# A change to a kernel

A Trainium2 kernel in Tile. Each change is traced through the code before it is run; then its result is given, and at the end why.

## The inputs

From the reference program:

~~~python
D_MODEL = 2048
BATCH = 1
SEQ = 256
DEPTH = 2
CONV_DIM = D_MODEL // 2
CONV_WIDTH = 31
NSA_HEADS = 16
NSA_HEAD_DIM = 64
NSA_KV_HEADS = 4
NSA_GROUP = NSA_HEADS // NSA_KV_HEADS
N_BRANCH = 3
CMP_LEN = 32
CMP_STRIDE = 16
CMP_HIDDEN = 2 * NSA_HEAD_DIM
SEL_LEN = 64
SEL_TOPK = 16
WINDOW = 512
Q_BLOCK = 128
FORCE_BONUS = 1e3
NEG_INF = -1e30
POOL_WINDOWS = (2, 4, 8, 16)
POOL_GROUPS = len(POOL_WINDOWS)
POOL_DIM = D_MODEL // POOL_GROUPS
D_FF = 4 * D_MODEL
EPS = 1e-6
Q_COLS = NSA_HEADS * NSA_HEAD_DIM
KV_COLS = NSA_KV_HEADS * NSA_HEAD_DIM
GATE_COLS = NSA_HEADS * N_BRANCH
IN_COLS = 2 * CONV_DIM + Q_COLS + 2 * N_BRANCH * KV_COLS + GATE_COLS
N_EVEN = (DEPTH + 1) // 2
N_ODD = DEPTH // 2
kernel_name = "hybrid_conv_nsa_pool_block"
_drawn_inputs = setup_inputs
def setup_inputs(seed: int = 0) -> dict:
    key = jax.random.key(seed)
    ks = jax.random.split(key, 24)
    nrm = lambda k, shape, s: jax.random.normal(k, shape, jnp.float32) * s
    dh = NSA_HEAD_DIM
    return {
        "x": nrm(ks[0], (BATCH, SEQ, D_MODEL), 1.0),
        "mix_norm": 1.0 + nrm(ks[1], (DEPTH, D_MODEL), 0.02),
        "mlp_norm": 1.0 + nrm(ks[2], (DEPTH, D_MODEL), 0.02),
        "w_mlp_in": nrm(ks[3], (DEPTH, D_MODEL, D_FF), D_MODEL ** -0.5),
        "w_mlp_out": nrm(ks[4], (DEPTH, D_FF, D_MODEL), D_FF ** -0.5),
        "w_in": nrm(ks[5], (N_EVEN, D_MODEL, IN_COLS), D_MODEL ** -0.5),
        "w_out": nrm(ks[6], (N_EVEN, D_MODEL, D_MODEL), D_MODEL ** -0.5),
        "conv_w": nrm(ks[7], (N_EVEN, CONV_WIDTH, CONV_DIM), CONV_WIDTH ** -0.5),
        "conv_b": nrm(ks[8], (N_EVEN, CONV_DIM), 0.01),
        "conv_ln_g": 1.0 + nrm(ks[9], (N_EVEN, CONV_DIM), 0.02),
        "conv_ln_b": nrm(ks[10], (N_EVEN, CONV_DIM), 0.01),
        "cmp_pos_k": nrm(ks[11], (N_EVEN, CMP_LEN, dh), 0.1),
        "cmp_pos_v": nrm(ks[12], (N_EVEN, CMP_LEN, dh), 0.1),
        "cmp_k_w1": nrm(ks[13], (N_EVEN, CMP_LEN * dh, CMP_HIDDEN), (CMP_LEN * dh) ** -0.5),
        "cmp_k_w2": nrm(ks[14], (N_EVEN, CMP_HIDDEN, dh), CMP_HIDDEN ** -0.5),
        "cmp_v_w1": nrm(ks[15], (N_EVEN, CMP_LEN * dh, CMP_HIDDEN), (CMP_LEN * dh) ** -0.5),
        "cmp_v_w2": nrm(ks[16], (N_EVEN, CMP_HIDDEN, dh), CMP_HIDDEN ** -0.5),
        "pool_w": nrm(ks[17], (N_ODD, POOL_GROUPS, POOL_DIM, POOL_DIM), POOL_DIM ** -0.5),
        "pool_scale": 1.0 + nrm(ks[18], (N_ODD, D_MODEL), 0.02),
        "final_norm": 1.0 + nrm(ks[19], (D_MODEL,), 0.02),
    }
def setup_inputs(seed=0):
    import zlib
    import numpy as np
    out = dict(_drawn_inputs(seed))
    spreads = {}
    factors = {'mix_norm': 3.814,
     'conv_b': 20.045,
     'conv_ln_g': 22.73,
     'conv_ln_b': 52.198,
     'cmp_pos_k': 8.0,
     'pool_scale': 17.466,
     'final_norm': 8.496,
     'mlp_norm': 7.187,
     'cmp_pos_v': 7.582}
    for name, (base, spread) in spreads.items():
        noise = np.random.default_rng([zlib.crc32(name.encode()), seed]).standard_normal(out[name].shape)
        drawn = base * np.exp(spread * noise) if base else spread * noise
        out[name] = __import__('jax').numpy.asarray(drawn.astype(out[name].dtype))
    for name, factor in factors.items():
        out[name] = (out[name] * factor).astype(out[name].dtype)
    return out
~~~

## The kernel

This version passes the check below. Parts that the changes do not touch are left out, as marked.

~~~python
from contextlib import ExitStack
import numpy as np
import concourse.bass as bass
import concourse.tile as tile
from concourse import mybir
from concourse._compat import with_exitstack
F32 = mybir.dt.float32
F32R = mybir.dt.float32r
AF = mybir.ActivationFunctionType
ALU = mybir.AluOpType
AX = mybir.AxisListType.X
PSUM = bass.MemoryType.PSUM
P = 128
S = 256
D = 2048
FF = 8192
KT = D // P
CONV = 1024
CW = 31
HEADS = 16
DH = 64
NCMP = 15
EPS = 1e-6
NEG = -1e30
AHEAD_DMA = 2
AHEAD_SPLIT = 2
RAW_BUFS = 3
PLAIN = 3
WARM = 4
RATE_GLU, RATE_KV, RATE_Q, RATE_O = 1.5, 1.3, 2.2, 1.5
W_BUFS = 3
O_ORDER = ((0, 0), (1, 0), (0, 1), (1, 1), (2, 0), (2, 1), (3, 0), (3, 1))
V_MIX0, V_MIX1, V_MLP0, V_MLP1, V_CB, V_LNG, V_LNB, V_PK, V_PV, V_PS, V_GF = 0, 16, 32, 48, 64, 72, 80, 88, 104, 120, 136
POOL_W = (2, 4, 8, 16)
class Weights:
    def __init__(self, tc, nc, pool, src, n):
        self.nc, self.pool, self.src, self.n = nc, pool, src, n
        self.raw, self.parts = {}, {}
        self.loaded = self.split = self.used = 0
        self.done, self.cut, self.lead, self.work = 0.0, 2, 0, self.pieces()
    def load(self, pieces=1):
        t = self.pool.tile([P, D], F32, tag="raw", bufs=RAW_BUFS, name="wraw")
        n = D // pieces
        for i in range(pieces):
            self.nc.sync.dma_start(t[:, i * n:(i + 1) * n], self.src[self.loaded, :, i * n:(i + 1) * n])
            yield
        self.raw[self.loaded] = t
        self.loaded += 1
    def load_to(self, k):
        while self.loaded <= min(k, self.n - 1):
            for _ in self.load():
                pass
    def pieces(self):
        nc = self.nc
        while self.split < self.n:
            if self.split >= PLAIN:
                raw = self.raw.pop(self.split)
                hi = self.pool.tile([P, D], F32R, tag="whi", bufs=W_BUFS, name="whi")
                lo = self.pool.tile([P, D], F32R, tag="wlo", bufs=W_BUFS, name="wlo")
# ... lines 60 to 73 left out
    def advance(self, k):
        while self.split < self.n and self.split + self.done < k:
            next(self.work)
    def quarter(self, q):
        self.advance(self.used + AHEAD_SPLIT - 1 + (q + 1) / 4)
    def next(self, k=4):
        u = self.used
        self.used += 1
        self.load_to(u + AHEAD_SPLIT + AHEAD_DMA)
        self.advance(u + AHEAD_SPLIT + self.lead)
        parts = (self.raw.pop(u),) if u < PLAIN else self.parts.pop(u)
        return [t.rearrange("p (k f) -> p k f", k=k) for t in parts]
@with_exitstack
def trunk(ctx: ExitStack, tc: tile.TileContext, a: dict, out: bass.AP, dump: dict | None = None):
# ... lines 88 to 90 left out
    const = ctx.enter_context(tc.tile_pool(name="const", bufs=1, side="left"))
    wpool = ctx.enter_context(tc.tile_pool(name="wpool", bufs=1, side="left"))
    act = ctx.enter_context(tc.tile_pool(name="act", bufs=1, side="left"))
    mm = nc.tensor.matmul
    W = Weights(tc, nc, wpool, a["ws"], a["ws"].shape[0])
    xraw = act.tile([P, KT, S], F32, tag="xr", bufs=1, name="xraw")
    vec = const.tile([P, a["vec"].shape[1]], F32, name="vec")
# ... lines 98 to 105 left out
    ident = const.tile([P, P], F32, name="ident")
    nc.scalar.dma_start(ident, a["ident"])
    identr = const.tile([P, P], F32R, name="identr")
    neg_half = const.tile([P, 2], F32, name="neg_half")
    nc.vector.memset(neg_half, -0.5)
    onesm = const.tile([P, P], F32, name="onesm")
    nc.vector.memset(onesm, 1.0 / CONV)
    def rms(ss, scale=1.0 / D):
        ms = const.tile([P, 2], F32, tag="ms", bufs=2, name="ms")
        nc.vector.tensor_scalar(ms, ss, scale, EPS, op0=ALU.mult, op1=ALU.add)
        r = const.tile([P, 2], F32, tag="r", bufs=2, name="r")
        nc.gpsimd.tensor_tensor(r, ms, neg_half, op=ALU.pow)
        return r
    def transpose(out, src):
        n = src.shape[0]
        nc.tensor.transpose(out, src, ident[0:n, 0:n])
    def split_evac(hi, lo, src):
        nc.scalar.activation(hi, src, AF.Copy)
        nc.vector.tensor_sub(lo, src, hi.bitcast(F32))
    xT = [None] * 4
    x = None
    def split_x_tile(dt, g0):
        if dt % 4 == 0:
            xT[dt // 4] = act.tile([P, 4, 512], F32R, tag="xT", bufs=4, name="xT")
        t, g = xT[dt // 4][:, dt % 4], vec[:, g0 + dt:g0 + dt + 1]
        nc.scalar.activation(t[:, 0:256], x[:, dt], AF.Copy, scale=g)
        nc.vector.scalar_tensor_tensor(t[:, 256:512], x[:, dt], g, t[:, 0:256].bitcast(F32),
                                       op0=ALU.mult, op1=ALU.subtract)
    with ExitStack() as mx:
        mix = mx.enter_context(tc.tile_pool(name="mix", bufs=1, side="right", reuse_waits="tile"))
        ps1 = mx.enter_context(ExitStack())
        ps = ps1.enter_context(tc.tile_pool(name="ps1", bufs=1, space=PSUM, reuse_waits="tile"))
        def acc1(n=256, dt=F32):
            return ps.tile([P, 512], dt, tag="acc", bufs=8, name="acc")[:, 0:n]
        zeros = mix.tile([P, 512], F32, tag="p", bufs=3, name="zeros")
# ... lines 141 to 143 left out
        def token_sum(src, out):
            for tok in range(2):
                mm(out[:, tok:tok + 1], src[:, tok * P:(tok + 1) * P], onesm[:, 0:1], start=(tok == 0), stop=True,
                   skip_group_check=True)
        def to_rows(src, t, out):
            for tok in range(2):
                transpose(t[:, tok * P:(tok + 1) * P], src[:, tok:tok + 1].to_broadcast([P, P]))
            nc.scalar.activation(out, t, AF.Copy)
        x32 = [mix.tile([P, 8, S], F32, tag="q8", bufs=2, name="x32") for _ in range(2)]
        sqt = mix.tile([P, 2, 4, S], F32, tag="e8", bufs=1, name="sq", padded_shape=[P, 2, 5, S])
# ... lines 154 to 165 left out
        r0 = const.tile([P, 2], F32, name="r0")
        rbc = mix.tile([P, S], F32, name="rbc")
        pss = acc1(2)
        def start_steps():
            yield lambda: token_sum(sq[0][:, 0], pss)
            yield lambda: nc.vector.tensor_copy(r0, rms(pss, CONV / D))
            yield lambda: None
            yield lambda: to_rows(r0, acc1(), rbc)
        for j in range(4):
            xT[j] = act.tile([P, 4, 512], F32R, tag="xT", bufs=4, name="xT")
            split_evac(xT[j][:, :, 0:256], xT[j][:, :, 256:512], x32[j // 2][:, 4 * (j % 2):4 * (j % 2) + 4])
        cw = const.tile([P, 8, CW], F32, name="cw")
# ... lines 178 to 181 left out
        def pump(n):
            nonlocal conv, credit
            credit = min(credit + n, 1000 if n > 100 else 24)
            while conv is not None and credit >= 1:
                what = next(conv, "end")
                if what == "end":
                    conv = None
                elif what == "wait":
                    return
                credit -= 1
        def beside(q):
            W.quarter(q)
            pump(rate)
            if steps:
                steps.pop(0)()
        def unit_cols(acc):
            w = W.next(16)
            for u in range(4):
                X = xT[u]
                for k in range(4):
                    kk_ = 4 * u + k
                    st, sp = kk_ == 0, kk_ == 15
                    if len(w) == 1:
                        mm(acc, w[0][:, kk_], x32[kk_ // 8][:, kk_ % 8], start=st, stop=sp)
                    else:
                        hi, lo = w
                        mm(acc, hi[:, kk_], X[:, k, 0:256], start=st, stop=False)
                        mm(acc, hi[:, kk_], X[:, k, 256:512], start=False, stop=False)
                        mm(acc, lo[:, kk_], X[:, k, 0:256], start=False, stop=sp)
                beside(u)
        def mm3_toks(acc, X, k, hi, lo, tok, first, last):
            xh, xl = X[:, k, tok * P:(tok + 1) * P], X[:, k, 256 + tok * P:256 + (tok + 1) * P]
            mm(acc, xh, hi, start=first, stop=False)
            mm(acc, xh, lo, start=False, stop=False)
            mm(acc, xl, hi, start=False, stop=last)
        ctile = act.tile([P, 8 * 286 + 8 * 256], F32, tag="xr", bufs=1, name="ctile")
# ... lines 218 to 221 left out
        csum = mix.tile([P, S], F32, name="csum")
# ... lines 223 to 243 left out
        def glu(ct, acc):
            sg = mix.tile([P, 256], F32, tag="row", bufs=4, name="sg")
            nc.vector.tensor_mul(sg, acc, rbc)
            nc.scalar.activation(sg, sg, AF.Sigmoid)
            nc.vector.tensor_mul(sg, sg, rbc)
            return sg
# ... lines 250 to 261 left out
        for i in range(2):
            t = mix.tile([P, KT, P], F32, tag="q8", bufs=2, name="w1")
            nc.gpsimd.dma_start(t, a["cmp_w1"][i])
            w1.append(t)
        w2 = const.tile([P, 2, P], F32, name="w2")
        nc.gpsimd.dma_start(w2, a["cmp_w2"])
        wgl = []
        for i in range(2):
            t = mix.tile([P, 512], F32, tag="tt", bufs=3, name="wgl")[:, 0:384]
            nc.gpsimd.dma_start(t, a["wgl"][:, i * 384:(i + 1) * 384])
            wgl.append(t.rearrange("p (k f) -> p k f", k=8))
        kk = mix.tile([P, 2, 5, 256], F32, tag="e8", bufs=1, name="kk")
        nc.gpsimd.memset(kk[:, :, 4], 0.0)
        for pr, v0 in enumerate((V_PK, V_PV)):
            nc.scalar.activation(kk[:, pr, 4, 0:32:2], vec[:, v0:v0 + 16], AF.Copy)
        def normed(acc, name):
            t = mix.tile([P, 256], F32, tag="row", bufs=4, name=name)
            nc.vector.tensor_mul(t, acc, rbc)
            return t
        for pr in range(2):
            for i in range(2):
# ... lines 283 to 285 left out
                for s in range(2):
                    src = t[64 * s:64 * s + 64]
                    nc.scalar.activation(kk[0:64, pr, 2 * i + s], src, AF.Copy)
                    nc.scalar.activation(kk[64:128, pr, 2 * i + s, 0:255], src[:, 1:256], AF.Copy)
        kk2 = mix.tile([P, 2, 2, 2, 256], F32R, name="kk2")
        klo = mix.tile([P, 2, 2, 256], F32R, name="klo")
        v = mix.tile([P, 2, 2, 256], F32, name="v")
        def keys_values(br):
            for i in range(2):
# ... lines 295 to 297 left out
                hi = mix.tile([P, 256], F32R, tag="row", bufs=4, name="khi")
                split_evac(hi, klo[:, i, br], t)
                for h in range(2):
                    for o in range(2):
                        nc.scalar.activation(kk2[64 * o:64 * o + 64, i, h, br], t[64 * h:64 * h + 64], AF.Copy)
            accs = [acc1() for _ in range(2)]
            for u in range(2):
                hi, lo = W.next(8)
                for tok in range(2):
                    for k in range(8):
                        mm3_toks(accs[tok], xT[2 * u + k // 4], k % 4, hi[:, k], lo[:, k], tok,
                                 u == 0 and k == 0, u == 1 and k == 7)
                        if k % 4 == 3:
                            beside(2 * tok + k // 4)
            for tok in range(2):
                nc.scalar.activation(v[:, br, tok], accs[tok], AF.Copy, scale=r0[:, tok:tok + 1])
        hid = mix.tile([P, 2, 4, 16], F32, name="hid")
        wg = [None]
        def hidden_steps(i):
            pc = []
            def product(k0):
                if k0 == 0:
                    pc.append(acc1(75))
                for k in range(k0, k0 + 4):
                    mm(pc[0], w1[i][:, k], kk[:, i, :, 2 * k:2 * k + 225:16], start=(k == 0), stop=(k == KT - 1))
            def silu():
                pb = const.tile([P, 1], F32, tag="pb", bufs=2, name="pb")
                nc.vector.tensor_copy(pb, pc[0][:, 60:61])
                hz = const.tile([P, 4, 15], F32, tag="hz", bufs=2, name="hz")
                nc.vector.tensor_scalar(hz.rearrange("p g n -> p (g n)"), pc[0][:, 0:60], pb, None, op0=ALU.add)
                hs = const.tile([P, 4, 15], F32, tag="hs", bufs=2, name="hs")
                nc.scalar.activation(hs, hz, AF.Sigmoid)
                nc.gpsimd.memset(hid[:, i, :, 15:16], 0.0)
                nc.vector.tensor_mul(hid[:, i, :, 0:15], hz, hs)
            return [lambda k0=k0: product(k0) for k0 in range(0, KT, 4)] + [silu]
        def split_gates():
            w = mix.tile([P, KT, P], F32R, tag="q8", bufs=2, name="wg")
            wg[0] = w
            for i in range(2):
                k = slice(8 * i, 8 * i + 8)
                nc.scalar.activation(w[:, k, 48:64], wgl[i][:, :, 0:16], AF.Copy, scale=0.0)
                split_evac(w[:, k, 0:48], w[:, k, 64:112], wgl[i])
        kcT = mix.tile([P, 2, 2, 2, 16], F32R, name="kcT")
        vb = mix.tile([P, 4, 4, 64], F32, name="vb")
        def cmp_keys():
            pc = acc1(64)
            mm(pc, w2[:, 0], hid[:, 0].rearrange("p g n -> p (g n)"), start=True, stop=True)
            kc = pc.rearrange("p (m h n) -> p m h n", m=2, h=2)
            nc.scalar.activation(kcT[:, :, :, 0], kc, AF.Copy)
            nc.scalar.activation(kcT[:, :, :, 1], kc, AF.Copy, scale=0.0)
            for half in range(2):
                b = slice(64 * half, 64 * half + 64)
                nc.vector.tensor_sub(kcT[b, :, half, 1], kc[b, :, half], kcT[b, :, half, 0].bitcast(F32))
        hv = mix.tile([P, 4, 4, 32], F32, tag="p", bufs=3, name="hv")
        nc.gpsimd.memset(hv, 0.0)
        nc.gpsimd.memset(vb, 0.0)
        def cmp_vals():
            for r in range(4):
                nc.scalar.activation(hv[:, :, r, 0:16], hid[:, 1], AF.Copy)
        def cmp_vals2():
            pc = acc1()
            for g in range(4):
                mm(pc[:, g * 64:(g + 1) * 64], hv[:, g].rearrange("p r n -> p (r n)"), w2[:, 1, 0:64],
                   start=True, stop=True)
            for r in range(4):
                nc.scalar.activation(vb[32 * r:32 * r + 32, :, r], pc[32 * r:32 * r + 32].rearrange(
                    "p (g d) -> p g d", g=4), AF.Copy)
        nop = lambda: None
        steps += [nop, nop] + hidden_steps(0) + hidden_steps(1) + [split_gates, cmp_keys,
                                                                   cmp_vals, nop, nop, cmp_vals2]
        keys_values(0)
        keys_values(1)
        assert not steps
        gates = mix.tile([P, 2, HEADS, 3], F32, name="gates")
# ... lines 372 to 376 left out
        gT = mix.tile([P, 256], F32, tag="row", bufs=4, name="gT")
        nc.scalar.activation(gT[0:112], pg, AF.Copy)
        pgt = [None]
        def gates_1():
            pgt = bank("T")[:, 0:224].rearrange("p (t c) -> p t c", t=2)
            for tok in range(2):
                transpose(pgt[:, tok], gT[0:112, tok * P:(tok + 1) * P])
            g = gates.rearrange("p t h b -> p t (h b)")
            nc.scalar.activation(g, pgt[:, :, 64:112], AF.Copy)
            nc.vector.tensor_add(g, g, pgt[:, :, 0:48])
            for tok in range(2):
                nc.scalar.activation(g[:, tok], g[:, tok], AF.Sigmoid, scale=r0[:, tok:tok + 1])
        masks = const.tile([P, P + 33], F32, name="masks")
        nc.gpsimd.dma_start(masks, a["masks"])
        cmaskr = const.tile([P, P], F32R, name="cmaskr")
        nc.scalar.activation(cmaskr, masks[:, 0:P], AF.Copy)
        valid = masks[:, P + 32:P + 33]
        madd = masks[:, P:P + 32].rearrange("p (t n) -> p t n", t=2)
        ps1.close()
        ps2 = mx.enter_context(ExitStack())
        ps = ps2.enter_context(tc.tile_pool(name="ps2", bufs=1, space=PSUM, reuse_waits="tile"))
        o_tok = mix.tile([P, 2, 1024], F32, tag="e8", bufs=1, name="o_tok")
        qT, Pt, Tt, SM, PV, PC, PP = {}, {}, {}, {}, {}, {}, {}
        def bank(tag, dt=F32):
            return ps.tile([P, 512], dt, tag=tag, bufs=2, name=tag)
        def of_step(s):
            return s // 4, s // 2 % 2, 1 - s % 2
        def scores(s):
            j, half, tok = of_step(s)
            n = P * (tok + 1)
            b = slice(64 * half, 64 * half + 64)
            S_ = bank("S")[:, 0:2 * n].rearrange("p (b k) -> p b k", b=2)
            q = qT[j][:, half, tok * P:(tok + 1) * P]
            mm(S_, q, kk2[:, j // 4, half, :, 0:n], start=True, stop=False)
            mm(S_, q[b], klo[b, j // 4, :, 0:n], start=False, stop=False)
            mm(S_[:, :, n - P:n], identr, cmaskr[:, None].to_broadcast([P, 2, P]), start=False, stop=True)
            if s % 4 == 0:
                SM[j] = const.tile([P, 2, 2, 2], F32, tag="sums", bufs=4, name="sums")
            nb = const.tile([P, 2], F32, tag="nb", bufs=3, name="nb")
            p = mix.tile([P, 2, n], F32, tag="p", bufs=3, name="p", padded_shape=[P, 2, 256])
            nc.vector.tensor_reduce(nb, S_, axis=AX, op=ALU.max, negate=True)
            nc.vector.tensor_scalar(nb, nb, r0[:, tok:tok + 1], None, op0=ALU.mult)
            for br in range(2):
                nc.scalar.activation(p[:, br], S_[:, br], AF.Exp, scale=r0[:, tok:tok + 1], bias=nb[:, br:br + 1],
                                     accum_out=SM[j][:, tok, half, br:br + 1])
            Pt[s] = p
        def transpose_p(s):
            tok = of_step(s)[2]
            n = 2 * (tok + 1)
            p = Pt.pop(s).rearrange("p b (k q) -> p (b k) q", q=P)
            tt = mix.tile([P, n, P], F32, tag="tt", bufs=3, name="tt", padded_shape=[P, 4, P])
            Tt[s] = tt
            t = bank("T")
            for i in range(n):
                transpose(t[:, i * P:(i + 1) * P], p[:, i])
            nc.scalar.activation(tt.rearrange("p b q -> p (b q)"), t[:, 0:n * P], AF.Copy)
        def values(s):
            j, half, tok = of_step(s)
            g = 2 * (j // 4) + half
            if s % 4 == 0:
                PV[j] = bank("PV").rearrange("p (t h b d) -> p t h b d", t=2, h=2, b=2)
            tt = Tt.pop(s)
            nk = tok + 1
            for br in range(2):
                for kb in range(nk):
                    mm(PV[j][:, tok, half, br], tt[:, br * nk + kb], v[:, br, kb, g * 64:(g + 1) * 64],
                       start=(s % 4 == 0 and br == 0 and kb == 0), stop=(kb == nk - 1), skip_group_check=True)
        def o_view(m, r):
            return o_tok[:, :, m * 512:(m + 1) * 512].rearrange("p t (h r d) -> p t h r d", h=2, r=4)[:, :, :, r]
        def combine(j):
            m, r = divmod(j, 4)
            w = const.tile([P, 2, 2, 2], F32, tag="w", bufs=2, name="w")
            nc.vector.reciprocal(w, SM.pop(j))
            nc.vector.tensor_mul(w, w, gates[:, :, 8 * m + r:8 * m + r + 5:4, 1:3])
            tmp = mix.tile([P, 2, 2, 2, 64], F32, tag="ln", bufs=3, name="cmb")
            nc.vector.tensor_tensor(tmp.rearrange("p t h b d -> p (t h b) d"),
                                    PV.pop(j).rearrange("p t h b d -> p (t h b) d"),
                                    w.rearrange("p t h b -> p (t h b)")[:, :, None].to_broadcast([P, 8, 64]),
                                    op=ALU.mult)
            nc.vector.tensor_add(o_view(m, r), tmp[:, :, :, 0], tmp[:, :, :, 1])
        def step(s):
            def run():
                if 0 <= s - 2 < 32:
                    transpose_p(s - 2)
                if s < 32:
                    scores(s)
                if 0 <= s - 3 < 32:
                    values(s - 3)
                if s >= 7 and s % 4 == 3:
                    combine((s - 7) // 4)
            return run
        def cmp_scores(j):
            m, r = divmod(j, 4)
            sc = bank("T")[:, 0:128].rearrange("p (t h i n) -> p t h i n", t=2, h=2, i=2)
            for tok in range(2):
                for half in range(2):
                    mm(sc[:, tok, half], qT[j][:, half, tok * P:(tok + 1) * P], kcT[:, m, half],
                       start=(tok == 0 and half == 0), stop=True, skip_group_check=True)
            if r == 0:
                PC[m] = mix.tile([P, 2, 2, 4, 16], F32, tag="scm", bufs=1, name="scm")
            lo = const.tile([P, 2, 2, 16], F32, tag="sclo", bufs=2, name="sclo")
            nc.scalar.activation(lo, sc[:, :, :, 1], AF.Copy)
            pc = PC[m][:, :, :, r]
            nc.vector.tensor_add(pc, sc[:, :, :, 0], lo)
            for tok in range(2):
                nc.vector.scalar_tensor_tensor(pc[:, tok], pc[:, tok], r0[:, tok:tok + 1],
                                               madd[:, tok, None].to_broadcast([P, 2, 16]),
                                               op0=ALU.mult, op1=ALU.add)
        def cmp_exp(m):
            PP[m] = mix.tile([P, 2, 2, 4, 32], F32, tag="pp", bufs=1, name="pp")
            nc.gpsimd.memset(PP[m], 0.0)
            cm = const.tile([P, 16], F32, tag="cm", bufs=2, name="cm")
            s3 = PC[m].rearrange("p t h r n -> p (t h r) n")
            nc.vector.tensor_reduce(cm, s3, axis=AX, op=ALU.max)
            nc.vector.tensor_tensor(s3, s3, cm[:, :, None].to_broadcast([P, 16, 16]), op=ALU.subtract)
            nc.scalar.activation(s3, s3, AF.Exp)
        def cmp_weigh(m):
            s3 = PC[m].rearrange("p t h r n -> p (t h r) n")
            sm = const.tile([P, 2, 2, 4], F32, tag="csm", bufs=2, name="csm")
            sm3 = sm.rearrange("p t h r -> p (t h r)")
            nc.vector.tensor_reduce(sm3, s3, axis=AX, op=ALU.add)
            nc.vector.reciprocal(sm3, sm3)
            for half in range(2):
                g = 2 * m + half
                nc.vector.tensor_mul(sm[:, :, half], sm[:, :, half], gates[:, :, 4 * g:4 * g + 4, 0])
            nc.vector.tensor_scalar(sm[:, 0], sm[:, 0], valid, None, op0=ALU.mult)
            pp = PP[m]
            nc.vector.tensor_tensor(pp.rearrange("p t h r n -> p (t h r) n")[:, :, 0:16], s3,
                                    sm3[:, :, None].to_broadcast([P, 16, 16]), op=ALU.mult)
            PC[m] = pp
        def cmp_transpose(m):
            t = bank("T")
            for tok in range(2):
                for half in range(2):
                    i = 2 * tok + half
                    transpose(t[:, i * P:(i + 1) * P], PC[m][:, tok, half].rearrange("p r n -> p (r n)"))
            pcT = mix.tile([P, 2, 2, P], F32, tag="ln", bufs=3, name="pcT")
            nc.scalar.activation(pcT.rearrange("p t g q -> p (t g q)"), t, AF.Copy)
            PC[m] = pcT
        def cmp_values(m):
            for half in range(2):
                g = 2 * m + half
                pv = bank("T")
                for tok in range(2):
                    mm(pv[:, tok * 256:(tok + 1) * 256], PC[m][:, tok, half], vb[:, g].rearrange("p r d -> p (r d)"),
                       start=(tok == 0), stop=True, skip_group_check=True)
                o = o_tok[:, :, g * 256:(g + 1) * 256]
                nc.vector.tensor_add(o, o, pv.rearrange("p (t d) -> p t d", t=2))
        yc = [None, None]
        ln = {}
        def ln_mean():
            pm = bank("T")[:, 0:256]
            mm(pm, onesm, csum, start=True, stop=True)
            ln["mean"] = mix.tile([P, 256], F32, tag="row", bufs=4, name="mean")
            nc.scalar.activation(ln["mean"], pm, AF.Copy)
        def ln_center(i):
            c = cacc[:, 2 * i:2 * i + 2]
            nc.vector.tensor_tensor(c, c, ln["mean"][:, None].to_broadcast([P, 2, 256]), op=ALU.subtract)
            ln[i] = mix.tile([P, 2, 256], F32, tag="ln", bufs=3, name="sq")
            nc.scalar.activation(ln[i], c, AF.Square)
        def ln_squares(i):
            sq = ln.pop(i)
            if i == 0:
                nc.vector.tensor_add(csum, sq[:, 0], sq[:, 1])
            else:
                for k in range(2):
                    nc.vector.tensor_add(csum, csum, sq[:, k])
        def ln_var():
            pv = bank("T")[:, 0:2]
            token_sum(csum, pv)
            ln["rstd"] = rms(pv, 1.0)
        def ln_rows():
            out = mix.tile([P, 256], F32, tag="row", bufs=4, name="rstd")
            to_rows(ln["rstd"], bank("T")[:, 0:256], out)
            ln["rstd"] = out
        def ln_scale(i):
            for ct in (2 * i, 2 * i + 1):
                nc.vector.scalar_tensor_tensor(cacc[:, ct], cacc[:, ct], vec[:, V_LNG + ct:V_LNG + ct + 1],
                                               ln["rstd"], op0=ALU.mult, op1=ALU.mult)
        def ln_swish(i):
            if i % 2 == 0:
                yc[i // 2] = mix.tile([P, 4, 512], F32R, tag="q8", bufs=2, name="yc")
            y = yc[i // 2]
            sg = mix.tile([P, 2, 256], F32, tag="ln", bufs=3, name="lsg")
            for k in range(2):
                ct = 2 * i + k
                nc.scalar.activation(sg[:, k], cacc[:, ct], AF.Sigmoid, bias=vec[:, V_LNB + ct:V_LNB + ct + 1])
                nc.vector.scalar_tensor_tensor(cacc[:, ct], cacc[:, ct], vec[:, V_LNB + ct:V_LNB + ct + 1],
                                               sg[:, k], op0=ALU.add, op1=ALU.mult)
            c = slice(2 * (i % 2), 2 * (i % 2) + 2)
            split_evac(y[:, c, 0:256], y[:, c, 256:512], cacc[:, 2 * i:2 * i + 2])
        both = lambda *fns: lambda: [f() for f in fns]
        one = lambda f, *a_: lambda: f(*a_)
        ln_steps = [ln_mean, nop] + [both(one(ln_center, i), one(ln_center, i + 1)) for i in (0, 2)]
        ln_steps += [both(one(ln_squares, i), one(ln_squares, i + 1)) for i in (0, 2)] + [ln_var, nop, ln_rows]
        ln_steps += [both(one(ln_scale, i), one(ln_swish, i)) for i in range(4)]
        yo = []
        def o_transposed(m, b):
            if not yo:
                yo.extend(act.tile([P, 4, 512], F32R, tag="xT", bufs=4, name="yo") for _ in range(2))
            tp = bank("T")
            for d2 in range(2):
                dt = 4 * m + 2 * b + d2
                for tok in range(2):
                    transpose(tp[:, d2 * 256 + tok * P:d2 * 256 + (tok + 1) * P], o_tok[:, tok, dt * P:(dt + 1) * P])
            split_evac(yo[m][:, 2 * b:2 * b + 2, 0:256], yo[m][:, 2 * b:2 * b + 2, 256:512],
                       tp.rearrange("p (d t) -> p d t", d=2))
        rate = RATE_Q
        steps += [gates_1]
        for j in range(8):
            if j == 7:
                steps[2] = both(steps[2], one(o_transposed, 0, 0))
                steps[3] = both(steps[3], one(o_transposed, 0, 1))
            qT[j] = mix.tile([P, 2, 256], F32R, tag="q", bufs=2, name="q")
            acc = bank("acc")[:, 0:256]
            unit_cols(acc)
            for h in range(2):
                b = slice(64 * h, 64 * h + 64)
                nc.scalar.activation(qT[j][b, h], acc[b], AF.Copy, scale=DH ** -0.5)
            for h in range(2):
                b, o = slice(64 * h, 64 * h + 64), slice(64 - 64 * h, 128 - 64 * h)
                nc.vector.scalar_tensor_tensor(qT[j][o, h], acc[b], DH ** -0.5, qT[j][b, h].bitcast(F32),
                                               op0=ALU.mult, op1=ALU.subtract)
            new = [step(4 * j + i) for i in range(4)]
            new[1] = both(new[1], one(cmp_scores, j))
            if j == 7:
                new += [step(s) for s in range(32, 36)]
            m = j // 4
            if j % 4 == 3:
                new[1] = both(new[1], one(cmp_exp, m))
                new[2] = both(new[2], one(cmp_weigh, m))
            if j == 4 or j == 7:
                new[-3] = both(new[-3], one(cmp_transpose, (j - 1) // 4))
                new[-1] = both(new[-1], one(cmp_values, (j - 1) // 4))
            if j == 0:
                new.insert(0, nop)
            steps += new
        rate = RATE_O
        xt = [None] * 4
        def load_x(i, n, tag, bufs):
            t = (act if tag == "xT" else mix).tile([P, n, S], F32, tag=tag, bufs=bufs, name="xt",
                                                   padded_shape=[P, 8, S])
            nc.sync.dma_start(t, a["xT"][:, 4 * i:4 * i + n])
            for q in range(n // 4):
                xt[i + q] = t[:, 4 * q:4 * q + 4]
        load_x(0, 8, "xT", 4)
        load_x(2, 4, "xT", 4)
        def o_half():
            if steps:
                steps.pop(0)()
            elif ln_steps and conv is None:
                ln_steps.pop(0)()
            pump(rate)
        accs = {}
        for dc, u in O_ORDER:
            if (dc, u) == (1, 0):
                while len(steps) > 4:
                    steps.pop(0)()
            if u == 0:
                accs[dc] = [bank("S" if dc == 1 else "acc").rearrange("p (f t) -> p f t", f=2) for _ in range(2)]
            if u == 1 and dc == 0:
                while steps:
                    steps.pop(0)()
                o_transposed(1, 0)
                o_transposed(1, 1)
                load_x(3, 4, "e8", 1)
            hi, lo = W.next()
            for k in range(4):
                X = yo[u][:, k]
                for ft in range(4):
                    acc = accs[dc][ft // 2][:, ft % 2]
                    f = slice(ft * P, (ft + 1) * P)
                    mm(acc, hi[:, k, f], X[:, 0:256], start=(u == 0 and k == 0 and ft % 2 == 0), stop=False,
                       skip_group_check=True)
                    mm(acc, hi[:, k, f], X[:, 256:512], start=False, stop=False, skip_group_check=True)
                    mm(acc, lo[:, k, f], X[:, 0:256], start=False, stop=(u == 1 and k == 3), skip_group_check=True)
                W.quarter(k)
                o_half()
            if u == 1:
                for i in range(2):
                    d = xt[dc][:, 2 * i:2 * i + 2]
                    nc.vector.tensor_add(d, d, accs[dc][i])
            if dc == 1 and u == 1:
                pump(1000)
                conv = None
        while ln_steps:
            ln_steps.pop(0)()
        if "cacc" in dump:
            nc.sync.dma_start(dump["cacc"], cacc)
# ... lines 666 to 668 left out
        ps = ctx.enter_context(tc.tile_pool(name="ps3", bufs=1, space=PSUM, reuse_waits="tile"))
        def bank3():
            return ps.tile([P, 512], F32, tag="acc", bufs=8, name="acc")
        x = act.tile([P, KT, S], F32, tag="xr", bufs=1, name="x")
        for i in range(8):
            hi, lo = W.next(8)
            acc = bank3().rearrange("p (f t) -> p f t", f=2)
            for k in range(8):
                X = yc[k // 4][:, k % 4]
                for ft in range(2):
                    f = slice(ft * P, (ft + 1) * P)
                    mm(acc[:, ft], hi[:, k, f], X[:, 0:256], start=(k == 0 and ft == 0), stop=False,
                       skip_group_check=True)
                    mm(acc[:, ft], hi[:, k, f], X[:, 256:512], start=False, stop=False, skip_group_check=True)
                    mm(acc[:, ft], lo[:, k, f], X[:, 0:256], start=False, stop=(k == 7), skip_group_check=True)
                if k % 2:
                    W.quarter(k // 2)
            nc.vector.tensor_add(x[:, 2 * i:2 * i + 2], xt[i // 2][:, 2 * (i % 2):2 * (i % 2) + 2], acc)
            for dt in (2 * i, 2 * i + 1):
                split_x_tile(dt, V_MLP0)
        if "x1" in dump:
            nc.sync.dma_start(dump["x1"], x)
    W.lead = 1
    mlp = ctx.enter_context(tc.tile_pool(name="mlp", bufs=1, side="right", reuse_waits="tile"))
    def add_squares(dt, ssq):
        if dt == 0:
            nc.scalar.activation(ssq, x[:, dt], AF.Square)
        else:
            j = mlp.tile([P, 256], F32, tag="sq", bufs=2, name="sq")
            nc.scalar.activation(j, x[:, dt], AF.Square)
            nc.vector.tensor_add(ssq, ssq, j)
    def ssq_tile():
        return mlp.tile([P, 256], F32, tag="ssq", bufs=2, name="ssq")
    def unit_wide(acc, X):
        hi, lo = W.next(16)
        for k in range(16):
            Xk = X[k // 4][:, k % 4]
            if k < 15:
                mm(acc, hi[:, k], Xk, start=(k == 0), stop=False)
            mm(acc[:, 0:256], lo[:, k], Xk[:, 0:256], start=False, stop=False)
        mm(acc, hi[:, 15], Xk, start=False, stop=True)
    def both_halves(acc):
        b = mlp.tile([P, 256], F32, tag="b", bufs=3, name="b")
        nc.scalar.activation(b, acc[:, 256:512], AF.Copy)
        t = mlp.tile([P, 256], F32, tag="t", bufs=3, name="t")
        nc.vector.tensor_add(t, acc[:, 0:256], b)
        return t
    def run_mlp(after):
        ssq = ssq_tile()
        r2 = mlp.tile([P, 256], F32, tag="r2", bufs=2, name="r2")
        for c in range(4):
            hT = []
            for ft in range(16):
                if ft % 4 == 0:
                    hT.append(mlp.tile([P, 4, 512], F32R, tag="h", bufs=5, name="h"))
                acc = bank3()
                unit_wide(acc, xT)
                t = both_halves(acc)
                nc.vector.scalar_tensor_tensor(t, t, 0.0, t, op0=ALU.max, op1=ALU.mult)
                h = hT[-1][:, ft % 4]
                split_evac(h[:, 0:256], h[:, 256:512], t)
                if c == 0 and 2 <= ft < 10:
                    add_squares(2 * ft - 4, ssq)
                    add_squares(2 * ft - 3, ssq)
                if c == 0 and ft == 12:
                    pr = bank3()[:, 0:256]
                    mm(pr, onesm, ssq, start=True, stop=True)
                    nc.vector.tensor_scalar(r2, pr, CONV / D, EPS, op0=ALU.mult, op1=ALU.add)
                    nc.vector.reciprocal(r2, r2)
            for dt in range(16):
# ... lines 739 to 745 left out
    def factor(ssq):
        pss = bank3()[:, 0:2]
        for tok in range(2):
            mm(pss[:, tok:tok + 1], ssq[:, tok * P:(tok + 1) * P], onesm[:, 0:1], start=(tok == 0), stop=True,
               skip_group_check=True)
        return rms(pss, CONV / D)
    pm = mlp.tile([P, 2, 4, 256], F32R, name="pm")
    for i in range(2):
        pmf = mlp.tile([P, 4, 256], F32, tag="z", bufs=4, name="pmf")
        nc.scalar.dma_start(pmf.rearrange("p g t -> p (g t)"), a["pm"][:, i * 1024:(i + 1) * 1024])
        nc.scalar.activation(pm[:, i], pmf, AF.Copy)
    first_cols = mlp.tile([P, 4, 15], F32, name="first_cols")
    nc.scalar.dma_start(first_cols.rearrange("p g t -> p (g t)"), a["first_cols"].to_broadcast([P, 60]))
    psw = mlp.tile([P, KT], F32, name="psw")
    for gi in range(4):
        nc.vector.tensor_scalar(psw[:, 4 * gi:4 * gi + 4], vec[:, V_PS + 4 * gi:V_PS + 4 * gi + 4],
                                1.0 / POOL_W[gi], None, op0=ALU.mult)
    ssq1 = ssq_tile()
    def after0(dt):
        split_x_tile(dt, V_MIX1)
        add_squares(dt, ssq1)
# ... lines 767 to 770 left out
    def pool_project(gi):
        hi, lo = W.next()
        acc = [bank3() for _ in range(2)]
        X = xT[gi]
# ... lines 775 to 782 left out
        z = [mlp.tile([P, 2, 512], F32R, tag="z", bufs=4, name="z") for _ in range(2)]
        for tok in range(2):
            r = r1[0][:, tok:tok + 1]
            nc.scalar.activation(z[tok][:, 0], acc[tok], AF.Copy, scale=r)
            nc.vector.scalar_tensor_tensor(z[tok][:, 1], acc[tok], r, z[tok][:, 0].bitcast(F32),
                                           op0=ALU.mult, op1=ALU.subtract)
        return z
    def pool_mean(gi, z):
        acc = [bank3().rearrange("p (f t) -> p f t", f=2) for _ in range(2)]
        for ft in range(4):
            o, f = acc[ft // 2][:, ft % 2], slice(ft * P, (ft + 1) * P)
            for i in range(2):
                mm(o, z[0][:, i, f], pm[:, 0, gi], start=(ft % 2 == 0 and i == 0), stop=False, skip_group_check=True)
                mm(o[:, P:256], z[1][:, i, f], pm[:, 1, gi, P:256], start=False, stop=(i == 1), skip_group_check=True)
        for i in range(2):
            o = acc[i][:, :, 0:15]
            nc.vector.tensor_tensor(o, o, first_cols[:, gi, None].to_broadcast([P, 2, 15]), op=ALU.mult)
        for ft in range(4):
            dt = 4 * gi + ft
            nc.vector.scalar_tensor_tensor(x[:, dt], acc[ft // 2][:, ft % 2], psw[:, dt:dt + 1], x[:, dt],
                                           op0=ALU.mult, op1=ALU.add)
            split_x_tile(dt, V_MLP1)
    z = {0: pool_project(0)}
    for gi in range(4):
        if gi < 3:
            z[gi + 1] = pool_project(gi + 1)
        pool_mean(gi, z.pop(gi))
    if "x3" in dump:
        nc.sync.dma_start(dump["x3"], x)
    ssq2 = ssq_tile()
    def last(dt):
        add_squares(dt, ssq2)
        nc.scalar.activation(x[:, dt], x[:, dt], AF.Copy, scale=vec[:, V_GF + dt:V_GF + dt + 1])
    run_mlp(last)
    r = factor(ssq2)
    row = bank3()[:, 0:256]
    for tok in range(2):
        transpose(row[:, tok * P:(tok + 1) * P], r[:, tok:tok + 1].to_broadcast([P, P]))
    rs = mlp.tile([P, 256], F32, tag="t", bufs=3, name="rs")
# ... lines 822 to 826 left out
def _units(w, k, f):
    K, F = w.shape
    u = w.reshape(K // (k * P), k, P, F // f, f).transpose(3, 0, 2, 1, 4)
    return u.reshape(-1, P, k * f)
# ... lines 831 to 843 left out
    def mlp(l):
        for c in range(4):
            fs = slice(c * 2048, (c + 1) * 2048)
            yield _units(n["w_mlp_in"][l][:, fs], 16, P)
            yield _units(n["w_mlp_out"][l][fs], 16, P)
# ... lines 849 to 859 left out
    madd = np.where(ok, 0.0, NEG).reshape(2, P, 16).transpose(1, 0, 2).reshape(P, 32)
# ... lines 861 to 878 left out
def kernel(**inputs):
    import concourse.bacc as bacc
    from concourse.bass_utils import run_bass_kernel_spmd
    arrays = _layout(inputs)
    nc = bacc.Bacc("TRN2", target_bir_lowering=False, num_devices=1)
    aps = {k: nc.dram_tensor(f"in_{k}", v.shape, mybir.dt.from_np(v.dtype), kind="ExternalInput").ap()
           for k, v in arrays.items()}
    out = nc.dram_tensor("out", (P, KT, S), F32, kind="ExternalOutput").ap()
    with tile.TileContext(nc) as tc:
        trunk(tc, aps, out)
    r = run_bass_kernel_spmd(nc, [{f"in_{k}": v for k, v in arrays.items()}], core_ids=[0])
    return r.results[0]["out"].transpose(2, 1, 0).reshape(1, S, D)
~~~

## The check

Each version is built for the chip and then run in the instruction-level simulator with its race detector on. The run must end, and the outputs must be finite and agree with the reference within bounds. A version can fail by a data race, a semaphore race, a deadlock, NaN or inf, wrong values, a read of memory that it has not written, or a refusal by the build. The simulator fills memory that was never written with NaN and refuses most reads of bytes that still belong to an earlier tile. Tile gives a tile its slot at its first write; tiles of one tag take their slots in the order in which the code first writes them, while other ready work may be reordered; a deadlock over slots is found when the kernel is built. The race detector takes semaphore waits and drains, with what follows from them, as order. Queue order serves between TensorE's matmuls and transposes, except in the row-tile case below; on another engine it does not order a compute instruction's write after an earlier compute instruction's read, whatever the distance. It also counts as data races, when nothing orders them, two engines on one PSUM bank and 32-partition quadrant, reads included; two matmuls from different row tiles of one tiling mode into one bank and quadrant; and two Pool instructions in which different Q7 cores both read or both write the same 16 partitions, the cores being counted from each operand's start partition. A wait on an engine's compute instruction covers its earlier compute instructions. Most reads of SBUF or PSUM bytes last written under another tensor's name are refused, padding included.

## Change 1, to the kernel above

~~~diff
--- before.py
+++ after.py
@@ -396,7 +396,7 @@
         ps2 = mx.enter_context(ExitStack())
         ps = ps2.enter_context(tc.tile_pool(name="ps2", bufs=1, space=PSUM, reuse_waits="tile"))
         o_tok = mix.tile([P, 2, 1024], F32, tag="e8", bufs=1, name="o_tok")
-        qT, Pt, Tt, SM, PV, PC, PP = {}, {}, {}, {}, {}, {}, {}
+        qT, Pt, Tt, SM, PV, PC, PP, ab = {}, {}, {}, {}, {}, {}, {}, {}
         def bank(tag, dt=F32):
             return ps.tile([P, 512], dt, tag=tag, bufs=2, name=tag)
         def of_step(s):
@@ -415,21 +415,27 @@
             nb = const.tile([P, 2], F32, tag="nb", bufs=3, name="nb")
             p = mix.tile([P, 2, n], F32, tag="p", bufs=3, name="p", padded_shape=[P, 2, 256])
             nc.vector.tensor_reduce(nb, S_, axis=AX, op=ALU.max, negate=True)
-            nc.vector.tensor_scalar(nb, nb, r0[:, tok:tok + 1], None, op0=ALU.mult)
-            for br in range(2):
-                nc.scalar.activation(p[:, br], S_[:, br], AF.Exp, scale=r0[:, tok:tok + 1], bias=nb[:, br:br + 1],
-                                     accum_out=SM[j][:, tok, half, br:br + 1])
-            Pt[s] = p
+            def exps():
+                for br in range(2):
+                    nc.scalar.activation(p[:, br], S_[:, br], AF.Exp, bias=nb[:, br:br + 1],
+                                         accum_out=SM[j][:, tok, half, br:br + 1])
+                return p
+            Pt[s] = exps
         def transpose_p(s):
-            tok = of_step(s)[2]
-            n = 2 * (tok + 1)
+            n = 2 * (of_step(s)[2] + 1)
             p = Pt.pop(s).rearrange("p b (k q) -> p (b k) q", q=P)
-            tt = mix.tile([P, n, P], F32, tag="tt", bufs=3, name="tt", padded_shape=[P, 4, P])
-            Tt[s] = tt
             t = bank("T")
             for i in range(n):
                 transpose(t[:, i * P:(i + 1) * P], p[:, i])
-            nc.scalar.activation(tt.rearrange("p b q -> p (b q)"), t[:, 0:n * P], AF.Copy)
+            def evac():
+                tt = mix.tile([P, n, P], F32, tag="tt", bufs=3, name="tt", padded_shape=[P, 4, P])
+                nc.scalar.activation(tt.rearrange("p b q -> p (b q)"), t[:, 0:n * P], AF.Copy)
+                return tt
+            Tt[s] = evac
+        def transposed():
+            for s in Tt:
+                if callable(Tt[s]):
+                    Tt[s] = Tt[s]()
         def values(s):
             j, half, tok = of_step(s)
             g = 2 * (j // 4) + half
@@ -456,18 +462,22 @@
             nc.vector.tensor_add(o_view(m, r), tmp[:, :, :, 0], tmp[:, :, :, 1])
         def step(s):
             def run():
+                transposed()
+                if 0 <= s - 1 < 32:
+                    Pt[s - 1] = Pt[s - 1]()
                 if 0 <= s - 2 < 32:
                     transpose_p(s - 2)
                 if s < 32:
                     scores(s)
-                if 0 <= s - 3 < 32:
-                    values(s - 3)
-                if s >= 7 and s % 4 == 3:
-                    combine((s - 7) // 4)
+                if 0 <= s - 4 < 32:
+                    values(s - 4)
+                if s >= 8 and s % 4 == 0:
+                    combine((s - 8) // 4)
             return run
         def cmp_scores(j):
             m, r = divmod(j, 4)
-            sc = bank("T")[:, 0:128].rearrange("p (t h i n) -> p t h i n", t=2, h=2, i=2)
+            transposed()
+            sc = (ab.pop(j)[:, 256:384] if j < 7 else bank("T")[:, 0:128]).rearrange("p (t h i n) -> p t h i n", t=2, h=2, i=2)
             for tok in range(2):
                 for half in range(2):
                     mm(sc[:, tok, half], qT[j][:, half, tok * P:(tok + 1) * P], kcT[:, m, half],
@@ -478,10 +488,7 @@
             nc.scalar.activation(lo, sc[:, :, :, 1], AF.Copy)
             pc = PC[m][:, :, :, r]
             nc.vector.tensor_add(pc, sc[:, :, :, 0], lo)
-            for tok in range(2):
-                nc.vector.scalar_tensor_tensor(pc[:, tok], pc[:, tok], r0[:, tok:tok + 1],
-                                               madd[:, tok, None].to_broadcast([P, 2, 16]),
-                                               op0=ALU.mult, op1=ALU.add)
+            nc.vector.tensor_add(pc, pc, madd[:, :, None].to_broadcast([P, 2, 2, 16]))
         def cmp_exp(m):
             PP[m] = mix.tile([P, 2, 2, 4, 32], F32, tag="pp", bufs=1, name="pp")
             nc.gpsimd.memset(PP[m], 0.0)
@@ -505,6 +512,7 @@
                                     sm3[:, :, None].to_broadcast([P, 16, 16]), op=ALU.mult)
             PC[m] = pp
         def cmp_transpose(m):
+            transposed()
             t = bank("T")
             for tok in range(2):
                 for half in range(2):
@@ -514,6 +522,7 @@
             nc.scalar.activation(pcT.rearrange("p t g q -> p (t g q)"), t, AF.Copy)
             PC[m] = pcT
         def cmp_values(m):
+            transposed()
             for half in range(2):
                 g = 2 * m + half
                 pv = bank("T")
@@ -567,13 +576,15 @@
             split_evac(y[:, c, 0:256], y[:, c, 256:512], cacc[:, 2 * i:2 * i + 2])
         both = lambda *fns: lambda: [f() for f in fns]
         one = lambda f, *a_: lambda: f(*a_)
-        ln_steps = [ln_mean, nop] + [both(one(ln_center, i), one(ln_center, i + 1)) for i in (0, 2)]
-        ln_steps += [both(one(ln_squares, i), one(ln_squares, i + 1)) for i in (0, 2)] + [ln_var, nop, ln_rows]
+        ln_steps = [ln_mean, nop, both(one(ln_center, 0), one(ln_center, 1))]
+        ln_steps += [both(one(ln_squares, i), one(ln_center, i + 2)) for i in range(2)]
+        ln_steps += [both(one(ln_squares, 2), one(ln_squares, 3)), ln_var, nop, ln_rows]
         ln_steps += [both(one(ln_scale, i), one(ln_swish, i)) for i in range(4)]
         yo = []
         def o_transposed(m, b):
             if not yo:
                 yo.extend(act.tile([P, 4, 512], F32R, tag="xT", bufs=4, name="yo") for _ in range(2))
+            transposed()
             tp = bank("T")
             for d2 in range(2):
                 dt = 4 * m + 2 * b + d2
@@ -582,32 +593,39 @@
             split_evac(yo[m][:, 2 * b:2 * b + 2, 0:256], yo[m][:, 2 * b:2 * b + 2, 256:512],
                        tp.rearrange("p (d t) -> p d t", d=2))
         rate = RATE_Q
+        W.cut = 4
         steps += [gates_1]
         for j in range(8):
             if j == 7:
                 steps[2] = both(steps[2], one(o_transposed, 0, 0))
                 steps[3] = both(steps[3], one(o_transposed, 0, 1))
             qT[j] = mix.tile([P, 2, 256], F32R, tag="q", bufs=2, name="q")
-            acc = bank("acc")[:, 0:256]
+            ab[j] = bank("acc")
+            acc = ab[j][:, 0:256]
             unit_cols(acc)
+            qf = mix.tile([P, 256], F32, tag="row", bufs=4, name="qf")
+            nc.vector.scalar_tensor_tensor(qf, acc, DH ** -0.5, rbc, op0=ALU.mult, op1=ALU.mult)
             for h in range(2):
                 b = slice(64 * h, 64 * h + 64)
-                nc.scalar.activation(qT[j][b, h], acc[b], AF.Copy, scale=DH ** -0.5)
+                nc.scalar.activation(qT[j][b, h], qf[b], AF.Copy)
             for h in range(2):
                 b, o = slice(64 * h, 64 * h + 64), slice(64 - 64 * h, 128 - 64 * h)
-                nc.vector.scalar_tensor_tensor(qT[j][o, h], acc[b], DH ** -0.5, qT[j][b, h].bitcast(F32),
-                                               op0=ALU.mult, op1=ALU.subtract)
+                nc.vector.tensor_sub(qT[j][o, h], qf[b], qT[j][b, h].bitcast(F32))
             new = [step(4 * j + i) for i in range(4)]
             new[1] = both(new[1], one(cmp_scores, j))
             if j == 7:
-                new += [step(s) for s in range(32, 36)]
+                new += [step(s) for s in range(32, 37)]
             m = j // 4
             if j % 4 == 3:
-                new[1] = both(new[1], one(cmp_exp, m))
-                new[2] = both(new[2], one(cmp_weigh, m))
-            if j == 4 or j == 7:
-                new[-3] = both(new[-3], one(cmp_transpose, (j - 1) // 4))
-                new[-1] = both(new[-1], one(cmp_values, (j - 1) // 4))
+                new[2] = both(new[2], one(cmp_exp, m))
+                new[3] = both(new[3], one(cmp_weigh, m))
+            if j == 4:
+                new[2] = both(new[2], one(cmp_transpose, 0))
+            if j == 5:
+                new[1] = both(new[1], one(cmp_values, 0))
+            if j == 7:
+                new[6] = both(new[6], one(cmp_transpose, 1))
+                new[8] = both(new[8], one(cmp_values, 1))
             if j == 0:
                 new.insert(0, nop)
             steps += new
@@ -688,7 +706,7 @@
                 split_x_tile(dt, V_MLP0)
         if "x1" in dump:
             nc.sync.dma_start(dump["x1"], x)
-    W.lead = 1
+    W.lead, W.cut = 1, 2
     mlp = ctx.enter_context(tc.tile_pool(name="mlp", bufs=1, side="right", reuse_waits="tile"))
     def add_squares(dt, ssq):
         if dt == 0:
~~~

### Trace

1. The hunks in order.
 - A dictionary `ab` is added.
 - `scores` drops the `r0` scaling and defers the exponentials into `exps` (tag "p", banks "S").
 - `transpose_p` defers its copy into `evac` (tag "tt", banks "T"), and `transposed()` flushes it.
 - `step` gains both flushes and moves `values` to s-4 and `combine` to s%4==0.
 - `cmp_scores` takes columns 256:384 of `ab[j]` for j<7, and one add of `madd` replaces two scaled adds.
 - `transposed()` is added to `cmp_transpose`, `cmp_values` and `o_transposed`.
 - `ln_steps` is reordered (tag "ln", 3 slots).
 - `W.cut` becomes 4, later 2.
 - The Q loop adds `qf` (tag "row", 4 slots), scaled by `rbc`, and builds `qT` from it.
 - The `new` list grows to step 36, with the cmp pieces moved.

2. Arithmetic. `rbc` is `to_rows(r0, ...)`, a [P, 256] row of the per-token factors. `qf = acc * DH**-0.5 * rbc` therefore carries the factor that `scale=r0` applied afterwards. The row maximum, the exponential and the cmp scores all use the normalised q once. The addition of -1e30 through `cmaskr` loses a factor and stays overwhelming. `gates_1` and `v` keep `r0`. Values agree.

3. Operands. `scalar_tensor_tensor(qf, acc, ..., rbc)` has one PSUM tensor. `tensor_sub(qT[j][o, h], qf[b], qT[j][b, h])` reads two SBUF tensors that both start at 0 or both at 64, so the hang that the Trainium skill's VectorE page ties to two SBUF inputs in different start quadrants does not arise. Only the output starts elsewhere. `madd[:, :, None]` is [P,2,1,16], broadcast to [P,2,2,16], with three free dimensions, as `o_view` adds already use. Here `madd`'s token index lines up with pc's token dimension.

4. Queue count. Unit 0 pops `gates_1`. Five entries are then queued (nop, 0..3). Unit 1 pops nop, 0, 1, 2. Unit 2 pops 3, 4, 5, 6. Unit j pops steps 4j-5..4j-2, and unit 7 pops 23..26. The remainder is 27 plus the nine of j=7, so 27..36.

5. Does `exps` run before its consumer? Step s sets `Pt[s-1] = Pt[s-1]()`, and `transpose_p(s-2)` pops a value materialised at step s-1. Step 0 skips this; step 1 materialises 0; step 32 materialises 31; step 33 transposes 31. p(s) is first written at step s+1 and read at s+2, which fits three slots. `S_`(s) is read by `exps` at step s+1 before `scores(s+1)`, which fits two banks.

6. Tt: the transpose for s runs in step s+2, `evac` at the latest at the start of s+3, and `values(s)` at s+4. Step 4 reads Tt[0], step 35 reads Tt[31]. `transposed` only reassigns existing keys, so the iteration does not change the dictionary's size. At most two or three tt tiles live at once, within 3.

7. Can a "T" bank be claimed while an unflushed one waits? `transpose_p` follows `transposed()` in each step. `cmp_scores`, `cmp_transpose`, `cmp_values` and `o_transposed` flush first. `gates_1` precedes all transposes. `ln_mean`, `ln_var` and `ln_rows` run only once `steps` is empty, after step 34 flushed 31. The bank rotation always reuses one whose copy is already issued.

8. PV and sums. `combine(j)` runs at step 4j+8, after `values(4j+4)`, which opened PV[j+1]. PV[j] was complete at step 4j+7. PV[2] opens at step 12, after `combine(0)` at 8. `combine(7)` falls at step 36. SM[j]'s last write is `exps` at step 4j+4, and its four slots cover three live ones.

9. Bank sharing: `ab[j]` holds q in 0:256 and cmp scores in 256:384. The start flag clears written-bits for the whole bank and quadrants (the Trainium skill's PSUM page), but the q group has already stopped, and cleared bits leave data intact; the `qf` read comes earlier in code on the same tile. The later three matmuls address columns whose bits are clear, so they overwrite. `cmp_scores(j)` is step 4j+1, in unit j+1, which accumulates in the other acc bank. `ab[j+2]` first writes in unit j+2. Check j=0: read in unit 1, reused in unit 2. j=6: step 25, in unit 7, before `accs[0]`. j=7 uses "T".

10. cmp chain. For m=0: `cmp_scores(3)` at 13, exp at 14, weigh at 15, transpose at 18, values at 21. `combine(3)` is at step 20, so `o_tok` of heads 0..7 is complete before the add. "scm" with one slot is rewritten at step 17, after weigh at 15. "pp" is read at 18 and rewritten at 30. pcT ("ln", 3 slots) lives from 18 to 21, past one `cmb`. For m=1: exp 30, weigh 31, transpose new[6]=34, values new[8]=36 after `combine(7)`.

11. `o_transposed(0, b)` attaches to `steps[2]` and `steps[3]` before unit 7, steps 25 and 26, after 21. yo takes the slots of xT[0] and xT[1] after u=0 and u=1 of the last unit have read them, in code order.

12. O phase: (0,0) pops 27..30; six remain, and the `while len(steps) > 4` loop pops 31 and 32. Step 32 holds `exps` of 31, the last reader of an "S" bank, before `accs[1]` claims both. (1,0) pops 33..36. `o_transposed(1, ...)` follows, then the "e8" load. This closes exactly.

13. LayerNorm: centre 0,1; squares 0 with centre 2; squares 1 with centre 3; squares 2,3. At most two or three sq tiles live. All centres precede `ln_scale`, csum starts at squares 0 after `ln_mean` read it, and mean is live until centre 3.

14. `qf` is read right after its write, so a row slot is held briefly. gT is read in unit 0, before `qf`. conv_ops, which may hold "row" tiles across a pump, is left out.

15. `W.cut` acts in `pieces`, left out. Both switches come after a call equivalent to `quarter(3)`, which advances to used+2, a whole unit; so no half-split unit is seen to straddle the change, provided the omitted gate lines keep that. The lines are not guessed further.

16. Weighing: no fault was found. The riskiest new access is the cmp scores in the second half of `ab[j]`, closed by `ab.pop(j)` running in unit j+1 before `ab[j+2]` is written; next comes "S" reuse, closed by the `len(steps) > 4` loop. Residual risk lies in `pieces` and conv_ops. The forecast is a pass.

Verdict before the run: it passes the check (chance of passing: 86 in 100).

### Result

The version passed the check.

## Why change 1 passed

A near version deadlocked:

~~~text
DeadlockException: Deadlock detected!
Tile acc_3300 (needed by I-3309, InstMatmult from kernel.py::661) is waiting for a slot of tag 'acc' (without tag= or offset=, a tile's tag is its name) of pool 'ps2' (bufs=2); all of that tag's slots are held by acc_3113, acc_3299.
Tile wraw_3504 (needed by I-3505, InstDMACopy from kernel.py::45) is waiting for a slot of tag 'raw' of pool 'wpool' (bufs=3); all of that tag's slots are held by wraw_2941, wraw_3114, wraw_3301.
If the tiles on a line above must be live at the same time, raise bufs= for their tag or give some of them another tag.
  line 899, in kernel: with tile.TileContext(nc) as tc:
~~~

From that version to this one:

~~~diff
--- before.py
+++ after.py
@@ -477,5 +477,6 @@
         def cmp_scores(j):
             m, r = divmod(j, 4)
-            sc = ab.pop(j)[:, 256:384].rearrange("p (t h i n) -> p t h i n", t=2, h=2, i=2)
+            transposed()
+            sc = (ab.pop(j)[:, 256:384] if j < 7 else bank("T")[:, 0:128]).rearrange("p (t h i n) -> p t h i n", t=2, h=2, i=2)
             for tok in range(2):
                 for half in range(2):
@@ -576,6 +577,7 @@
         both = lambda *fns: lambda: [f() for f in fns]
         one = lambda f, *a_: lambda: f(*a_)
-        ln_steps = [ln_mean, nop] + [both(one(ln_center, i), one(ln_center, i + 1)) for i in (0, 2)]
-        ln_steps += [both(one(ln_squares, i), one(ln_squares, i + 1)) for i in (0, 2)] + [ln_var, nop, ln_rows]
+        ln_steps = [ln_mean, nop, both(one(ln_center, 0), one(ln_center, 1))]
+        ln_steps += [both(one(ln_squares, i), one(ln_center, i + 2)) for i in range(2)]
+        ln_steps += [both(one(ln_squares, 2), one(ln_squares, 3)), ln_var, nop, ln_rows]
         ln_steps += [both(one(ln_scale, i), one(ln_swish, i)) for i in range(4)]
         yo = []
@@ -616,9 +618,13 @@
             m = j // 4
             if j % 4 == 3:
-                new[1] = both(new[1], one(cmp_exp, m))
-                new[2] = both(new[2], one(cmp_weigh, m))
-            if j == 4 or j == 7:
-                new[-3] = both(new[-3], one(cmp_transpose, (j - 1) // 4))
-                new[-1] = both(new[-1], one(cmp_values, (j - 1) // 4))
+                new[2] = both(new[2], one(cmp_exp, m))
+                new[3] = both(new[3], one(cmp_weigh, m))
+            if j == 4:
+                new[2] = both(new[2], one(cmp_transpose, 0))
+            if j == 5:
+                new[1] = both(new[1], one(cmp_values, 0))
+            if j == 7:
+                new[6] = both(new[6], one(cmp_transpose, 1))
+                new[8] = both(new[8], one(cmp_values, 1))
             if j == 0:
                 new.insert(0, nop)
~~~

The tightest place is the last q tile's bank. `ab[j] = bank("acc")` is now held until `cmp_scores(j)` reads columns 256:384, at step 4j+1. For j=6 that is step 25, popped in unit 7. For j=7 it would be step 29, but unit 7 pops only 23..26 and step 29 is popped inside the (0,0) pass. Before that pass `accs[dc]` takes two banks of "acc", with `bufs=2`.

The near version used `ab.pop(j)[:, 256:384]` for every j. Its message fits: `acc_3300`, needed by a matmul, waits while `acc_3113` and `acc_3299` hold both slots. They are likely ab[7], accs[0][0] and, waiting, accs[0][1]. The matmuls into accs[0][1] stand ahead of `cmp_scores(7)` on TensorE, so the release never comes. The `wraw_3504` line is likely a consequence.

Here `if j < 7 else bank("T")[:, 0:128]` leaves `qf` as ab[7]'s last reader, before the O loop, and `transposed()` first issues the copy out of the pending "T" bank. The rule, slots held until the last use, comes from the message and the code. The schedule hunk and the `ln_steps` hunk were not run apart from it.

The trace in hindsight. The forecast was right. Step 9 decided it: "j=6: step 25, in unit 7, before `accs[0]`. j=7 uses "T"". Steps 4 and 12 supply the pop counts and recount correctly.

Step 8 is false in "four slots cover three live ones": SM[j+2] is first written by `exps` at step 4j+9, after `combine(j)` at 4j+8, so two hold slots.

Step 11 is false for `yo[1]`: a slot is given at the first write, and `yo[1]` is first written in `o_transposed(1, 0)`, after `load_x(0, 8, "xT", 4)` and `load_x(2, 4, "xT", 4)` have each written a tile of that tag. It is therefore the fourth claim on "xT" counting from `yo[0]`, not the second, so the step does not show that it takes the slot of xT[1]; the four claims still fit the four slots. Steps 6 and 13 hedge with "two or three"; the count is two in both. Step 15 guesses at `pieces`, and step 14 leaves conv_ops open. The pass settles both doubts for the check, not for the chip.

To carry over. When a change adds a later reader to a rotating PSUM tile, find the step in which the last trip's reader is popped and compare it with the next phase's claims on the same tag, because the loop's last tile can meet a phase that takes every slot.
